# A change to a kernel

A Trainium2 kernel in raw Bass. Each change is traced through the code before it is run; then its result is given, and at the end why.

## The inputs

From the reference program:

~~~python
D_MODEL = 1024
BATCH = 1
SEQ = 256
DEPTH = 1
CHUNK = 64
Q_BLOCK = 128
SB_HEADS = 8
SB_HEAD_DIM = 64
SB_WIDTH = SB_HEADS * SB_HEAD_DIM
RW_HEADS = 8
RW_HEAD_DIM = 64
RW_WIDTH = RW_HEADS * RW_HEAD_DIM
W_LORA = 64
A_LORA = 64
G_LORA = 128
GN_EPS = RW_HEAD_DIM * 1e-5
N_BRANCH = 2
SB_COLS = 3 * SB_WIDTH
RW_COLS = 3 * RW_WIDTH + W_LORA + A_LORA + G_LORA
GATE_COLS = N_BRANCH * D_MODEL
IN_COLS = SB_COLS + RW_COLS + GATE_COLS
D_FF = ((8 * D_MODEL + 3 * 256 - 1) // (3 * 256)) * 256
RMS_EPS = 1e-6
D_MIX = D_MODEL
POOL_WIDTH = D_MIX // 4
POOL_WINDOWS = (2, 4, 8, 16)
N_POOL_GROUPS = len(POOL_WINDOWS)
POOL_GROUP_DIM = POOL_WIDTH // N_POOL_GROUPS
SSD_WIDTH = D_MIX - POOL_WIDTH
SSD_HEAD_DIM = 64
SSD_HEADS = SSD_WIDTH // SSD_HEAD_DIM
SSD_GROUPS = 4
SSD_HEADS_PER_GROUP = SSD_HEADS // SSD_GROUPS
SSD_STATE = 128
SSD_CONV = 4
SSD_CHUNK = 128
SSD_CONV_DIM = SSD_WIDTH + 2 * SSD_GROUPS * SSD_STATE
N_EXPERT_GROUPS = 4
EXPERTS_PER_GROUP = 8
TOP_K = 2
def setup_inputs(seed=0):
    out = dict(first_inputs(seed))
    for name, value in second_inputs(seed + 1).items():
        if name != "x":
            out[name + "_2"] = value
    return out
def setup_inputs(seed=0):
    import zlib
    import numpy as np
    out = dict(_drawn_inputs(seed))
    spreads = {}
    factors = {'lnx_b': 3.911, 'conv_b_2': 3.17, 'b_group_2': 8.0, 'b_router_2': 4.998, 'd_skip_2': 3.068}
    for name, (base, spread) in spreads.items():
        noise = np.random.default_rng([zlib.crc32(name.encode()), seed]).standard_normal(out[name].shape)
        drawn = base * np.exp(spread * noise) if base else spread * noise
        out[name] = __import__('jax').numpy.asarray(drawn.astype(out[name].dtype))
    for name, factor in factors.items():
        out[name] = (out[name] * factor).astype(out[name].dtype)
    return out
~~~

## The kernel

This version passes the check below. Parts that the changes do not touch are left out, as marked.

~~~python
import numpy as np
import concourse.bass as bass
from concourse import mybir
from contextlib import ExitStack
F32 = mybir.dt.float32
F32R = mybir.dt.float32r
U8 = mybir.dt.uint8
I32 = mybir.dt.int32
ALU = mybir.AluOpType
ACT = mybir.ActivationFunctionType
AX = mybir.AxisListType
P = 128
SEQ = 256
NT = SEQ // P
D = 1024
KD = D // P
HEADS = 8
DH = 64
WID = HEADS * DH
PAIRS = HEADS // 2
CH = 64
QUAD = 32
ROWS = 2 * QUAD
SB_COLS = 3 * WID
RW_COLS = 3 * WID + 256
FF = 2816
KF = FF // P
GN_EPS = DH * 1e-5
EPS = 1e-6
DECAY = -float(np.exp(-0.5))
GRP = 4
SH = 12
SR = SH // GRP
POOL = 256
SSD = 768
XBC = SSD + 2 * GRP * P
MX = XBC // P
WINDOWS = (2, 4, 8, 16)
EXPERTS = 32
EG = 4
EPG = EXPERTS // EG
EF = 512
KE = EF // P
BIG = 1e30
SLOT = 4096
CAP = 64
RING = 3
# ... lines 48 to 56 stand in the diff
        out[n] = (at, at + w)
        at += w
    return out, at
CONST, NCONST = const_layout()
def host_constants():
    c = np.zeros((P, NCONST), np.float32)
    i, j = np.arange(P)[:, None], np.arange(P)[None, :]
    same = (i // CH) == (j // CH)
    def put(name, v):
        a, b = CONST[name]
        c[:, a:b] = v
    put("ident", i == j)
    put("ones", 1.0)
    put("neg_suffix", -1.0 * (i >= j))
    put("neg_ones", -1.0)
    put("strict", i < j)
    r, t = i % CH, np.arange(CH)[None, :]
    put("gram_mask", np.concatenate([r < t, r <= t] * 2, axis=1))
    put("eye", r == t)
    put("head_block", same)
    put("head_mean", same / DH)
    put("scan_reset", (np.arange(SEQ) % CH != 0)[None, :])
    a, b = CONST["head_sum"]
    s = np.zeros((P, PAIRS, QUAD), np.float32)
    t = np.zeros((P, PAIRS, P), np.float32)
    for p in range(PAIRS):
        for h in range(2):
            s[h * DH:(h + 1) * DH, p, 2 * (p % 2) + h] = 1
            t[QUAD * (p // 2) + 2 * (p % 2) + h, p, h * DH:(h + 1) * DH] = 1
    c[:, a:b] = s.reshape(P, -1)
# ... lines 87 to 95 left out
def host_level_masks():
    i, j = np.arange(CH)[:, None], np.arange(CH)[None, :]
    m = np.zeros((P // CH, CH, 2, LEVELS, CH), np.float32)
# ... lines 99 to 187 left out
BUFFERS = [
    ("junk", D, MERGE, MIXED), ("first_junk", D, NORM1, NORM1), ("parrow", NPAR * P, NORM1, RW), ("g1", D, PREP, MIXED), ("g2", D, PREP, MOE),
    ("wua", WID, NORM1, RW), ("gup", WID, NORM1, RW), ("cb", KD * 32, NORM1, MIXED), ("npost", D, MERGE, POST1),
    ("xn0", NT * D, NORM1, NORM1), ("lvlf", 2 * LEVELS * CH, NORM1, RW),
# ... lines 192 to 200 left out
    ("modp", 2 * 512, TOKENS, GATES), ("gm", NT * HEADS * 4 * CH, WKV, WKV), ("dd", NT * HEADS * CH, WKV, WKV),
    ("ddT", NT * HEADS * CH, WKV, WKV), ("xx", NT * HEADS * CH, WKV, WKV), ("up", NT * HEADS * DH, WKV, WKV),
# ... lines 203 to 205 left out
    ("mo", NT * D, POST1, POST1), ("xn1", NT * D, POST1, FFN), ("fpost", D, FFN, DOWN),
# ... lines 207 to 211 left out
    ("mgh", KD * SEQ, MERGE, POST1), ("sil", 2 * SEQ, FFN, FFN), ("dno", NT * D, DOWN, DOWN),
    ("xn2", NT * D, DOWN, PROJ2),
# ... lines 214 to 221 left out
    ("xn3", NT * D, MIXED, MOE), *[(f"ew13_{n}", SLOT, MIXED, MOE) for n in range(2)],
# ... lines 223 to 225 left out
    ("xh", NT * D, MOE, MOE), ("one", 4 * P, MOE, MOE), ("onew", 4 * P, MOE, MOE), ("oneT", SEQ, MOE, MOE),
    *[(f"ew2_{n}", SLOT // 2, MIXED, MOE) for n in range(4)],
]
PLACED = {
# ... lines 230 to 240 left out
    "cum": 23552, "gates0": 23552, "hh1": 23552, "dno": 23552, "wp": 23552, "sz": 24064, "xh": 24064, "tmp": 24576,
# ... lines 242 to 255 left out
def build(nc, A, out):
    BANK = plan_banks()
    ctx = ExitStack()
    with ctx:
        sems = {}
        def S(name):
            if name not in sems:
                sems[name] = ctx.enter_context(nc.semaphore(name))
            return sems[name]
# ... lines 265 to 270 left out
        con = sb("con", [P, NCONST])
        lvl = sb("lvl", [P, 2 * LEVELS * CH], U8)
        parcol = sb("parcol", [P, PARBLOCK[-1]])
        xres = sb("xres", [P, NT, D])
# ... lines 275 to 281 left out
        bank = [ctx.enter_context(nc.psum_tensor(f"bank{b}", [P, 512], F32)) for b in range(8)]
        bank_full = [S(f"bank_full{b}") for b in range(8)]
        bank_free = [S(f"bank_free{b}") for b in range(8)]
        def K(name):
            a, b = CONST[name]
            return con[:, a:b]
        def par(name, n=0, w=1):
            return parcol[:, PARCOL[name] + n:PARCOL[name] + n + w]
        def lmask(lv, turned):
            m = lvl[:, (turned * LEVELS + lv) * CH:(turned * LEVELS + lv + 1) * CH]
            return m.unsqueeze(1).to_broadcast([P, 4, CH])
        at = [0]
        def tiny(w):
            at[0] += w
            assert at[0] <= 616
            return small[:, at[0] - w:at[0]]
        ss, ms, sd, rstd = ([tiny(4) for _ in range(7)] for _ in range(4))
        omu, total, pc, modc = tiny(14), tiny(16), tiny(16), tiny(48)
        wgr = tiny(KD * 36).rearrange("p (k e) -> p k e", k=KD)
        rbias, dtb, alog, dsk, csil = tiny(36), tiny(SH), tiny(SH), tiny(SH), tiny(KD)
        gss, gms, spare, b_perm, slot_gate = tiny(8), tiny(8), tiny(3), tiny(16), tiny(1)
        def B(name, *dims):
            a, b = where[name]
            ap = arena[:, a:b]
            if len(dims) == 1:
                return ap.rearrange("p (a b) -> p a b", a=dims[0])
            if len(dims) == 2:
                return ap.rearrange("p (a b c) -> p a b c", a=dims[0], b=dims[1])
            if len(dims) == 3:
                return ap.rearrange("p (a b c d) -> p a b c d", a=dims[0], b=dims[1], c=dims[2])
# ... lines 312 to 318 stand in the diff
            ("rT", 4), ("lora", 2), ("a", 4), ("lw", 4), ("kk", 4), ("cum", 4), ("qk", 8), ("v", NT)))
        nmr = B("nmr")
        kr = B("kr", PAIRS, NT, 2)
        az, rz = B("az", HEADS), B("rz", HEADS)
        vp, zb = B("vp", NT, HEADS), B("zb", NT, HEADS)
        btok, ktok = B("btok", NT), B("ktok", NT)
        modp = {c: (junk[:, 512 * (c % 2):512 * (c % 2) + 512] if c in ADA_LATE else B("modp", 2)[:, c % 2])
                for c in ADA_EARLY + ADA_LATE}
        gm, dd, ddT, xx, up, tk = (B(n, NT, HEADS) for n in ("gm", "dd", "ddT", "xx", "up", "tk"))
        phi, psi = B("phi", 2, PAIRS), B("psi", 3, PAIRS)
        ryT, yT, orw = B("ry", PAIRS), B("y", PAIRS), B("orw", PAIRS)
        gates = [B(f"gates{j // 4}", 4)[:, j % 4] for j in range(16)]
        mo, dno, fT, sil = B("mo", NT), B("dno", NT), B("fT", KF), B("sil", 2)
        hi, hi_rw = ([rounded(f"{b}_high{n}", [SLOT], "arena", where[f"{b}{n}"][0]) for n in range(3)] for b in ("hi", "hrw"))
        fh, fT_lo = (rounded(n, [KF, SEQ], "arena", where[b][0]) for n, b in (("f_high", "fh"), ("f_low", "fT")))
        hT_hi = {n: rounded(f"h{n}_high", [KD, SEQ], "arena", where[f"hh{n}"][0]) for n in (0, 1, 2, 3)}
        hT0_lo, hT3_lo = (rounded(f"h{n}_low", [KD, SEQ], "arena", where[f"hl{n}"][0]) for n in (0, 3))
        osb_hi, osb_lo, orw_hi, orw_lo = (rounded(n, [PAIRS, SEQ], "arena", where[b][0]) for n, b in (
            ("osb_high", "osbh"), ("osb_low", "osb"), ("orw_high", "orwh"), ("orw_low", "orw")))
        hT_lo, ring_lo = rounded("h_low", [KD, SEQ], "hT"), rounded("ring_low", [RING, SLOT], "ring")
        merged_hi = rounded("merged_high", [KD, SEQ], "arena", where["mgh"][0])
        merged_lo = [rounded(f"merged_low{n}", [4, SEQ], "arena", where[f"gates{n}"][0]) for n in range(2)]
        u, sz, xraw, xs, band = B("u", NT), B("sz", NT), B("xraw", MX), B("xs", MX), B("band", GRP)
        wp, dif = B("wp", 2), B("dif", 2)
        dtr, dtmp, da = (B(n, NT)[:, :, 0:SH] for n in ("dt", "dtmp", "da"))
        acs, ea = B("acs", 3), B("ea", 2)
        dec, cbm = B("dec", NT, SH), B("cbm", NT, GRP)
        xtok, btk, xc, xde, st, yo = B("xtok", NT), B("btk"), B("xc", NT), B("xde"), B("st"), B("yo")
        ys, ysq, mixT, gtmp = B("ys", NT), B("ysq", NT), B("mixT", KD), B("xn3")[:, 2 * EF:3 * EF]
        gated, mixed_junk = B("ysq")[:, 0:512], B("ysq")[:, 512:512 + D]
        sa, ac = B("sa", NT), B("ac", NT)
        acT = [B("acT", KE), B("xn3")[:, 0:EF].rearrange("p (f t) -> p f t", f=KE)]
        lg, gate, rs = B("lg", NT), B("gate", NT), B("rs")
        posq, gateq, onew, square_out = B("posq"), B("gateq"), B("onew", NT, 2), B("xh")[:, 0:D]
        hg = hT
        one, oneT = rounded("one_r", [NT, 2 * P], "arena", where["one"][0]), rounded("one_turned", [SEQ], "arena", where["oneT"][0])
        x_hi, x_lo = (rounded(n, [NT, D], "arena", where[b][0]) for n, b in (("x_high", "xh"), ("x_low", "xn3")))
# ... lines 356 to 361 stand in the diff
            b, turn = BANK[key]
            if turn:
                pe.wait_ge(bank_free[b], turn)
            return bank[b]
        def full(key):
            return bank_full[BANK[key][0]], 1
        def filled(eng, key):
            b, turn = BANK[key]
            eng.wait_ge(bank_full[b], turn + 1)
            return bank[b]
        def free(key):
            return bank_free[BANK[key][0]], 1
        def drained(eng, key):
            b, turn = BANK[key]
            eng.wait_ge(bank_free[b], turn + 1)
        def cols(w, c0, c1):
            return w[:, c0:c1].rearrange("(k p) c -> p k c", p=P)
        w_in, w_in2 = A["w_in"][0], A["w_in_2"][0]
        W = []
        def stream(key, parts, last):
            W.append((key, parts, last))
        for c in (3, 1, 0, 2):
            a, b = SB_COLS + c * 512, min(SB_COLS + c * 512 + 512, SB_COLS + RW_COLS)
            stream(("rw", c), [(0, cols(w_in, a, b))], ("rw", min(2 * c + 1, 6)))
        for c, last in enumerate((("qk", 1), ("qk", 3), ("v", 1))):
            stream(("sb", c), [(0, cols(w_in, c * 512, c * 512 + 512))], last)
        def gate_columns(c):
            a = SB_COLS + RW_COLS + c * 512
            stream(("gate", c), [(0, cols(w_in, a, a + 512))], ("ga", 2 * c + 1))
        gate_columns(0)
        def modulation(c):
            stream(("ada", c), [(0, cols(A["w_ada_2"][0], c * 512, c * 512 + 512))], ("ad", c))
# ... lines 394 to 397 left out
        stream("sb_out", [(0, cols(A["w_sb_out"][0], 0, D))], ("sem", "sb_used", 1))
        stream("rw_out", [(0, cols(A["w_rw_out"][0], 0, D))], ("mg", KD - 1))
        for n in range(2):
            stream(("wo", n), [(0, cols(A["w_o"][0], n * 512, n * 512 + 512))], ("mo", 1, n))
        for c in range(KF // 2):
            stream(("ff", c), [(0, cols(A["w_ffn_gate"][0], c * 256, c * 256 + 256)),
                               (2048, cols(A["w_ffn_up"][0], c * 256, c * 256 + 256))], ("ff", 2 * c + 1))
        DOWN_K = (0, 2, 6, 10, 14, 18, KF)
        n_down = len(DOWN_K) - 1
        for c in range(n_down):
            stream(("down", c), [(0, cols(A["w_ffn_down"][0][DOWN_K[c] * P:DOWN_K[c + 1] * P, :], 0, D))],
# ... lines 409 to 414 left out
        for n in range(2):
            stream(("out2", n), [(0, cols(A["w_out_2"][0], n * 512, n * 512 + 512))], ("mx", 1, n))
# ... lines 417 to 463 left out
        EP = EXPERTS // 2
# ... lines 465 to 469 left out
        w13s = [[x.rearrange("p (k c) -> p k c", k=4) for x in two]
                for two in ([base[:, n * SLOT:(n + 1) * SLOT] for n in range(2)], [B(f"ew13_{n}") for n in range(2)])]
        w2s = [[[base[:, 2 * SLOT + c * SLOT // 2:2 * SLOT + (c + 1) * SLOT // 2] for c in range(2)], [B(f"ew2_{4 + c}") for c in range(2)]],
               [[B(f"ew2_{2 * x + c}") for c in range(2)] for x in range(2)]]
        w2s = [[[c.rearrange("p (k c) -> p k c", k=2) for c in x] for x in q] for q in w2s]
        head_odd = B("ew13_2", 2)
# ... lines 476 to 479 left out
        w13_d = A["w13_2"][0].rearrange("e (p k) c -> p e k c", p=P)
        w2_d = A["w2_2"][0].rearrange("e (p k) c -> p e k c", p=P)
        x_tok = A["x"][0].rearrange("(i p) d -> p i d", p=P)
# ... lines 483 to 485 left out
        def _(sp):
            sp.dma_start(xres[:, :, :], x_tok).then_inc(S("x_in"), 16)
            def parameters(t):
                a = 0
                for name, r in PAR[t]:
                    src = A[name].rearrange("x y z -> (x y z)") if len(A[name].shape) == 3 else \
                        A[name].rearrange("x y -> (x y)")
# ... lines 493 to 495 left out
            sp.dma_start(con[:, 0:P], A["consts"][:, 0:P]).then_inc(S("ident_in"), 16)
            freed_by = {}
            def bcast(dst, src, n):
                return sp.dma_start(dst, src.partition_broadcast(P)).then_inc(S(n), 16)
            for n, (key, parts, last) in enumerate(W):
                r = n % RING
                if n == 2:
                    sp.dma_start(con[:, P:NCONST], A["consts"][:, P:NCONST]).then_inc(S("con_in"), 16)
                    for t in range(1, NPAR):
                        parameters(t)
                if n == 3:
                    sp.dma_start(wua[0:64, :], A["w_up"][0]).then_inc(S("small_in"), 16)
                    sp.dma_start(wua[64:128, :], A["a_up"][0]).then_inc(S("small_in"), 16)
                    sp.dma_start(gup[:, :], A["g_up"][0]).then_inc(S("small_in"), 16)
                    sp.dma_start(B("lvlf"), A["levels"]).then_inc(S("lvl_in"), 16)
                if key == ("ada", 3):
                    bcast(dtb, A["dt_bias_2"][0], "router_in")
                    sp.dma_start(wgr[:, :, 0:EG], A["w_group_2"][0].rearrange("(p k) c -> p k c", p=P)).then_inc(S("router_in"), 16)
                    sp.dma_start(wgr[:, :, EG:36], A["w_router_2"][0].rearrange("(p k) c -> p k c", p=P)).then_inc(S("router_in"), 16)
                    bcast(rbias[:, 0:EG], A["b_group_2"][0], "router_in")
                    bcast(rbias[:, EG:36], A["b_router_2"][0], "par2_in")
                    bcast(alog, A["a_log_2"][0], "par2_in")
                    bcast(dsk, A["d_skip_2"][0], "par2_in")
# ... lines 519 to 530 left out
                if key == ("ada", 0):
                    sp.wait_ge(S("bk_bar"), 1)
                    bcast(g1, A["b_ada_2"][0, 2 * D:3 * D], "gate_in")
                    bcast(g2, A["b_ada_2"][0, 5 * D:6 * D], "gate_in")
                    sp.dma_start(b_perm, A["b_ada_2"][0, 3 * D:5 * D].rearrange("(s p k) -> p s k", s=2, k=KD)
# ... lines 536 to 586 left out
            with sp.Fori(0, EP // 2 - 1 - LEADING // 2) as it:
# ... lines 588 to 595 left out
        def _(pe):
            mm = nc.tensor.matmul
            ident = K("ident")
            def keep_busy(ps, n):
                for _ in range(n):
                    mm(ps[:, 0:512], ident, con[:, 0:512], start=True, stop=True)
            def norm_transposes(s):
                for kk in range(4):
# ... lines 604 to 606 left out
                    for k2 in range(2):
                        for i in range(NT):
# ... lines 609 to 611 left out
                            last = nc.tensor.transpose(ps[:, (k2 * NT + i) * P:(k2 * NT + i + 1) * P],
                                                       xn[s][:, i, k * P:(k + 1) * P], ident)
# ... lines 614 to 663 left out
            def to_columns(t):
# ... lines 665 to 667 left out
                nc.tensor.transpose(ps[:, 0:rows], parrow[0:rows, t, :], ident[0:rows, 0:rows]).then_inc(*full(("par", t)))
# ... lines 669 to 793 left out
            def to_tokens(i):
                for a in range(4):
                    ps = write(pe, ("tok", i, a))
                    for p in range(PAIRS):
                        t = slice(i * P, (i + 1) * P)
                        src = (kr[:, p, i, 0, :], bT[:, p, t], kT[:, p, t], vT[:, p, t])[a]
                        last = nc.tensor.transpose(ps[:, p * P:(p + 1) * P], src, ident)
# ... lines 801 to 806 left out
            def later_weights(h, ps):
                mm(ps[:, 0:SEQ], K("neg_suffix"), rz[:, h, 0:SEQ], start=False, stop=False, skip_group_check=True)
                mm(ps[:, P:SEQ], K("neg_ones"), rz[:, h, SEQ:SEQ + P], start=False, stop=False, skip_group_check=True)
                mm(ps[:, SEQ:SEQ + P], K("neg_suffix"), rz[:, h, SEQ:SEQ + P], start=False, stop=True,
# ... lines 811 to 845 left out
            half = [slice(CH * c, CH * c + CH) for c in range(2)]
            both = [(i, q) for i in range(NT) for q in range(2)]
            CROSS = ((0, 0), (1, 1), (0, 1), (1, 0))
            def grams(i, q):
                ps = [write(pe, ("g", i, q, e)) for e in range(2)]
                for a in range(2):
                    p = 2 * q + a
                    for n, src in enumerate((bh, kh)):
                        for e, c in CROSS:
                            w = slice(4 * CH * a + 2 * CH * n, 4 * CH * a + 2 * CH * (n + 1))
                            last = mm(ps[e][half[c], w].rearrange("s (x t) -> s x t", x=2),
                                      src[half[e], p, i * P + CH * c:i * P + CH * (c + 1)],
# ... lines 858 to 860 left out
            def group(key, q, left, right, w=CH):
# ... lines 862 to 869 left out
            for i, q in both:
                for e in range(2):
                    drained(pe, ("g", i, q, e))
                group(("n", i, q), q, lambda h, r: gm[r, i, h, 0:CH], lambda h, r: K("eye")[r, :])
            for lv in range(1, LEVELS):
                for i, q in both:
# ... lines 876 to 881 left out
                    group(("x", i, lv, q), q, lambda h, r: gm[r, i, h, 0:CH], lambda h, r: dd[r, i, h, :])
# ... lines 883 to 891 left out
            for i, q in both:
                group(("w1", i, q), q, lambda h, r: gm[r, i, h, 2 * CH:3 * CH], lambda h, r: vp[r, i, h, :])
# ... lines 894 to 899 left out
            def at(p):
                return slice(p * CH, (p + 1) * CH)
            def ry_of(i):
# ... lines 903 to 905 left out
                for p in range(PAIRS):
                    for c, e in CROSS:
                        h = 2 * p + e
                        last = mm(ps[c][half[e], at(p)], tk[half[c], i, h, :], gm[half[c], i, h, CH:2 * CH], start=True, stop=True)
# ... lines 910 to 940 left out
            def y_inside(i):
                for c in range(2):
                    ps = write(pe, ("y", i, c))
                    for p in range(PAIRS):
                        for n in range(2):
                            for e in range(2):
                                h = 2 * p + e
                                left, n0 = ((up, CH), (vp, 3 * CH))[n]
                                last = mm(ps[half[e], at(p)], left[half[c], i, h, :], gm[half[c], i, h, n0:n0 + CH],
                                          start=(p == 0 and n == 0), stop=False, skip_group_check=True)
                    last.then_inc(*(full(("y", i, c)) if (i, c) == (0, 0) else (S("y_inside"), 1)))
            def y_before(k):
# ... lines 953 to 957 left out
                for p in range(PAIRS):
                    for r in half:
                        last = mm(ps[r, at(p)], psi[r, k - 1, p, :], ryT[r, p, k * CH:(k + 1) * CH], start=False,
# ... lines 961 to 1061 left out
            def tile_transposes(i):
                for c in range(4):
# ... lines 1064 to 1067 left out
                    for k2 in range(2):
                        k = 2 * c + k2
                        last = nc.tensor.transpose(ps[:, k2 * P:(k2 + 1) * P], xn[2][:, i, k * P:(k + 1) * P], ident)
# ... lines 1071 to 1145 left out
            def transposes(key, pairs):
                ps = write(pe, key)
                for c, src in pairs:
                    last = nc.tensor.transpose(ps[:, c * P:(c + 1) * P], src, ident)
# ... lines 1150 to 1202 left out
            def last_transposes(i):
                for c in range(4):
# ... lines 1205 to 1207 left out
                    for k2 in range(2):
                        k = 2 * c + k2
                        last = nc.tensor.transpose(ps[:, k2 * P:(k2 + 1) * P], xn[3][:, i, k * P:(k + 1) * P], ident)
# ... lines 1211 to 1228 left out
            for n, terms in enumerate(((("strict", 0),), (("ones", 0), ("strict", 1)), (("ones", 0), ("ones", 1)))):
# ... lines 1230 to 1239 left out
            def clear_sums():
                pe.wait_ge(S("zero"), 1)
                for b in range(4):
                    mm(bank[b][:, 0:512], rs[0:1, 0:1].to_broadcast([1, P]), con[0:1, 0:512], start=True, stop=False,
                       skip_group_check=True)
            def residual_sums():
                pe.wait_ge(S("x_new"), 6)
                for i in range(NT):
                    for n in range(2):
                        mm(bank[2 * i + n][:, 0:512], ident, xres[:, i, n * 512:(n + 1) * 512], start=True, stop=False,
                           skip_group_check=True)
            def gather(half, b0):
                for k in range(4 * half, 4 * half + 4):
# ... lines 1253 to 1257 left out
                    if k % 2:
                        last.then_inc(S("gathered"), 1)
# ... lines 1260 to 1277 left out
            def turn_ac(p):
                pe.wait_ge(S("ac"), p + 1)
                for f in range(KE):
                    last = nc.tensor.transpose(bank[6][:, f * P:(f + 1) * P], ac[:, 0, f * P:(f + 1) * P], ident)
                last.then_inc(S("turns"), 1)
            def turn_weights(q, quads):
                pe.wait_ge(S("onew"), quads)
                for i in range(NT):
                    last = nc.tensor.transpose(bank[7][:, i * P:(i + 1) * P], onew[:, i, q, :], ident)
                last.then_inc(S("w_turns"), 1)
            def expert_out(p, q, turn):
                pe.wait_ge(S("ac_turned"), p + 1)
                for c in range(KE // 2):
                    pe.wait_ge(w2_full[q][c], turn * 32 + 32)
                    for n in range(2):
                        for f in (2 * c, 2 * c + 1):
                            for x in range(2):
                                last = mm(both(4 + n, x), acT[0][:, f, x * CAP:(x + 1) * CAP],
                                          w2s[q][x][f // 2][:, f % 2, n * 512:(n + 1) * 512], start=(f == 0), stop=(f == KE - 1))
                        if c == KE // 2 - 1 and n == 0:
                            last.then_inc(S("y_first"), 1)
                    last.then_inc(S("w2_used"), 1)
            def combine(p):
                pe.wait_ge(S("y_low"), p * 2 + 2)
                pe.wait_ge(S("w_turned"), p + 1)
                for i in range(NT):
                    for n in range(2):
                        for y in (y_hi[n], y_lo[:, n, :]):
                            last = mm(bank[2 * i + n][:, 0:512], oneT[:, i * P:(i + 1) * P], y, start=False, stop=False,
                                      skip_group_check=True)
                    if isinstance(p, int) and p == EP - 1:
                        last.then_inc(S("summed"), 1)
            pe.wait_ge(S("x_split"), NT)
            pe.wait_ge(S("one"), 1)
            gather(0, 4)
            gather(1, 6)
            pe.wait_ge(S("crowded"), 1)
            many = pe.value_load(crowded[0:1, 0:1])
            with pe.If(many < 1):
                hidden(0, 0, 1)
                residual_sums()
                turn_ac(0)
                turn_weights(0, 1)
                expert_out(0, 0, 0)
                with pe.Fori(0, EP // 2 - 1) as it:
                    p = it * 2 + 1
                    hidden(p, 1, it + 1)
                    pe.wait_ge(S("one"), it + 2)
                    pe.wait_ge(S("y_slots"), p * 2)
                    gather(0, 4)
                    turn_ac(p)
                    combine(p - 1)
                    pe.wait_ge(S("hg"), it * 4 + 6)
                    gather(1, 4)
                    turn_weights(1, it + 1)
                    pe.wait_ge(S("hg"), it * 4 + 8)
                    expert_out(p, 1, it)
                    p = it * 2 + 2
                    hidden(p, 0, it + 2)
                    combine(p - 1)
                    turn_ac(p)
                    turn_weights(0, it + 2)
                    expert_out(p, 0, it + 1)
                hidden(EP - 1, 1, EP // 2)
                combine(EP - 2)
                turn_ac(EP - 1)
                turn_weights(1, EP // 2)
                expert_out(EP - 1, 1, EP // 2 - 1)
                keep_busy(bank[6], 3)
                combine(EP - 1)
            with pe.Else():
                clear_sums()
                with pe.Fori(0, EP // 2) as two:
                    for q in range(2):
# ... lines 1352 to 1356 left out
                        for x in range(2):
# ... lines 1358 to 1363 left out
                            for i in range(NT):
                                pe.wait_ge(S("act_out"), it * 4 + (2 * x + i + 1))
                                for f in range(KE):
                                    last = nc.tensor.transpose(bank[4 + 2 * i][:, f * P:(f + 1) * P],
                                                               ac[:, i, f * P:(f + 1) * P], ident)
# ... lines 1369 to 1381 left out
        def _(act):
            A_ = nc.scalar.activation
            def bcast(dst, src, n):
                return act.dma_start(dst, src.partition_broadcast(P)).then_inc(S(n), 16)
# ... lines 1386 to 1537 left out
            for lv in range(1, LEVELS):
                for i, q in both:
                    ps = filled(act, ("x", i, lv, q))
                    A_(xx[:, i, 4 * q:4 * q + 4, :], four(ps, CH), ACT.Copy).then_inc(*free(("x", i, lv, q)))
                ada_rows(ADA_EARLY[lv + 1])
            for i, q in both:
                ps = filled(act, ("w1", i, q))
                A_(zb[:, i, 4 * q:4 * q + 4, 0:DH], four(ps, CH), ACT.Copy).then_inc(*free(("w1", i, q)))
# ... lines 1546 to 1551 left out
            for i in range(NT):
                for c in range(2):
                    ps = filled(act, ("y", i, c))
                    t = i * P + CH * c
                    A_(yT[:, :, t:t + CH], four(ps, CH), ACT.Copy).then_inc(*free(("y", i, c)))
# ... lines 1557 to 1578 left out
            bcast(npost, A["norm_mix_post"][0], "npost_in")
# ... lines 1580 to 1588 left out
            bcast(fpost, A["norm_ffn_post"][0], "post_in")
# ... lines 1590 to 1642 left out
            act.dma_start(band, A["bands"].rearrange("p (g t) -> p g t", g=GRP)).then_inc(S("pool_in"), 16)
            for g in range(GRP):
                act.dma_start(wp[64 * (g % 2):64 * (g % 2) + 64, g // 2, :], A["w_pool_2"][0, g]).then_inc(S("pool_in"), 16)
# ... lines 1646 to 1702 left out
                    ada_rows(8)
                for a in range(2):
                    ps = filled(act, ("mt", i, a))
                    for c in range(4 if a == 0 else 2):
                        m = 4 * a + c
                        ins = A_(mixT[:, 2 + m, i * P:(i + 1) * P], ps[:, c * P:(c + 1) * P], ACT.Copy,
                                 scale=par("ssd_norm_w_2", m))
                    ins.then_inc(*free(("mt", i, a)))
            ada_rows(9)
            def last_root(i):
                act.wait_ge(S("x_new"), 4 + i + 1)
                next_square()
                A_(mixed_junk, xres[:, i, :], ACT.Square, accum_out=ss[5][:, i:i + 1]).then_inc(S("sq"), 1)
                act.wait_ge(S("tile_ms"), 2 * NT + i + 1)
                A_(sd[5][:, i:i + 1], ms[5][:, i:i + 1], ACT.Sqrt).then_inc(S("tile_sd"), 1)
            def last_columns(i):
                for c in (0, 2):
                    ps = filled(act, ("x5", i, c))
                    for k2 in range(2):
                        k = 2 * c + k2
                        ins = A_(hT[:, k, i * P:(i + 1) * P], ps[:, k2 * P:(k2 + 1) * P], ACT.Identity,
                                 scale=modc[:, 32 + k:33 + k], bias=modc[:, 24 + k:25 + k])
                    ins.then_inc(*free(("x5", i, c)))
            def x_high(i):
                act.wait_ge(S("xn"), 6 + i + 1)
                A_(x_hi[:, i, :], xn[3][:, i, :], ACT.Copy).then_inc(S("x_high"), 1)
            last_root(0)
            x_high(0)
            act.wait_ge(S("mod_last"), 1)
            last_columns(0)
# ... lines 1733 to 1738 stand in the diff
            A_(rtb[1][:, 0:NT], rtb[1][:, 0:NT], ACT.Exp).then_inc(S("v_exp"), 1)
            act.wait_ge(S("crowded"), 1)
            many = act.value_load(crowded[0:1, 0:1])
            with act.If(many < 1):
                def gathered(t, half, b):
                    act.wait_ge(S("gathered"), t * 4 + (2 * half + 1))
                    for k2 in range(2):
                        k = 4 * half + k2
                        ins = A_(hg[:, k, :], bank[b][:, k2 * SEQ:(k2 + 1) * SEQ], ACT.Identity, bias=modc[:, 24 + k:25 + k],
                                 scale=modc[:, 32 + k:33 + k])
                    ins.then_inc(S("hg"), 1)
                def silu(p):
                    act.wait_ge(S("w13_used"), p * 4 + 4)
                    A_(sa[:, 0, :], bank[6][:, :], ACT.Silu).then_inc(S("sa"), 1)
                def turned(p):
                    act.wait_ge(S("turns"), p + 1)
                    A_(acT[0][:, :, :], bank[6][:, :].rearrange("p (f t) -> p f t", f=KE), ACT.Copy).then_inc(S("ac_turned"), 1)
                def slots_out(p):
                    for n in range(2):
                        act.wait_ge(S("y_slots"), p * 2 + (n + 1))
                        A_(y_hi[n], y_out[:, n, :], ACT.Copy).then_inc(S("y_high"), 1)
                def pair(p):
                    silu(p)
                    turned(p)
                    slots_out(p)
                gathered(0, 0, 4)
                gathered(0, 1, 6)
                pair(0)
                with act.Fori(0, EP // 2 - 1) as it:
                    p = it * 2 + 1
                    silu(p)
                    gathered(it + 1, 0, 4)
                    turned(p)
# ... lines 1772 to 1783 stand in the diff
                            act.wait_ge(S("hidden"), it * 8 + (4 * x + 2 * i + 2))
                            A_(sa[:, i, :], bank[4 + 2 * i][:, :], ACT.Silu).then_inc(S("sa"), 1)
                        for i in range(NT):
                            act.wait_ge(S("turns"), it * 4 + (2 * x + i + 1))
                            A_(acT[i][:, :, :], bank[4 + 2 * i][:, :].rearrange("p (f t) -> p f t", f=KE), ACT.Copy
                               ).then_inc(S("turned"), 1)
            load_root(2)
            for i in range(NT):
                act.wait_ge(S("summed"), i + 1)
                for n in range(2):
                    next_square()
                    A_(square_out[:, 0:512], bank[2 * i + n][:, :], ACT.Square, accum_out=ss[6][:, 2 * i + n:2 * i + n + 1]
                       ).then_inc(S("sq"), 1)
                act.wait_ge(S("ms"), WHOLE_NORM[6] + i)
                A_(sd[6][:, i:i + 1], ms[6][:, i:i + 1], ACT.Sqrt).then_inc(S("sd"), 1)
            act.wait_ge(S("y_out"), 2 * NT)
            act.dma_start(out_tok[:, 1, 512:D], xres[:, 1, 512:D]).then_inc(S("stored"), 16)
        @block.gpsimd
        def _(pool):
            pool.wait_ge(S("csil"), 1)
            nc.gpsimd.tensor_copy(cb, csil.unsqueeze(2).to_broadcast([P, KD, 32])).then_inc(S("cb"), 1)
            strict = K("strict").unsqueeze(1).unsqueeze(1).to_broadcast([P, 4, 2, P])
            def diagonal(buf, half):
                return buf[:, 4 * half:4 * half + 4, :].rearrange("p h (b t) -> p h b t", b=3)[:, :, 0:3:2, :]
            pool.wait_ge(S("con_in"), 16)
            for half in range(2):
                pool.wait_ge(S("att_ln"), half + 1)
                hs = slice(4 * half, 4 * half + 4)
                nc.gpsimd.tensor_tensor(rz[:, hs, :], rz[:, hs, :], az[:, hs, :], ALU.add).then_inc(S("att_sum"), 1)
                pool.wait_ge(S("att_sum"), half + 1)
                nc.gpsimd.tensor_tensor(diagonal(rz, half), diagonal(rz, half), strict, ALU.mult).then_inc(S("att_sp"), 1)
            for half in range(2):
                pool.wait_ge(S("att_x"), half + 1)
                nc.gpsimd.tensor_tensor(diagonal(az, half), diagonal(az, half), strict, ALU.mult).then_inc(S("att_w"), 1)
            eye = K("eye").unsqueeze(1).to_broadcast([P, NT * HEADS, CH])
# ... lines 1819 to 1830 left out
        def _(dve):
# ... lines 1832 to 1840 left out
            def inverse_root(n, halves):
# ... lines 1842 to 1848 left out
                V.tensor_scalar(ms[n][:, 0:NT], src, 1.0 / D, EPS, ALU.mult, ALU.add).then_inc(S("ms"), 1)
# ... lines 1850 to 1921 left out
            for n, j in enumerate(RW_ORDER):
# ... lines 1923 to 1935 left out
                if j == 3:
# ... lines 1937 to 1943 left out
                    link(V.tensor_copy(lvl[:, :], B("lvlf")))
# ... lines 1945 to 1951 left out
                    ch = cum.rearrange("p m (c t) -> p m c t", t=CH)
                    tot = total.rearrange("p (m c) -> p m c", c=4)
                    V.tensor_copy(tot.unsqueeze(3), ch[:, :, :, CH - 1:CH])
# ... lines 1955 to 1990 left out
            V.tensor_tensor(ch, cast(tot.unsqueeze(3), P, 4, 4, CH), ch, ALU.subtract).then_inc(S("to_end"), 1)
# ... lines 1992 to 2020 left out
            def four(ps):
                return ps[:, 0:4 * CH].rearrange("p (h t) -> p h t", h=4)
# ... lines 2023 to 2036 left out
            gram_mask = cast(K("gram_mask").unsqueeze(1), P, 2, 4 * CH)
            for i, q in both:
                for e in range(2):
                    ps = filled(dve, ("g", i, q, e))
                    V.tensor_tensor(gm[:, i, 4 * q + e:4 * q + 4:2, :], ps[:, :].rearrange("p (a t) -> p a t", a=2), gram_mask,
# ... lines 2042 to 2044 left out
            for i, q in both:
# ... lines 2046 to 2050 left out
                V.copy_predicated(ddT[:, i, hs, :], lmask(0, 1), gm[:, i, hs, 0:CH]).then_inc(S("dt_first"), 1)
# ... lines 2052 to 2062 left out
            def ry_out(i):
                for c in range(2):
                    ps = filled(dve, ("ry", i, c))
                    t = i * P + CH * c
                    V.tensor_tensor(ryT[:, :, t:t + CH], four(ps), kr[:, :, i, 1, CH * c:CH * c + CH], ALU.add
# ... lines 2068 to 2071 left out
            def phi_out(k):
                ps = filled(dve, ("phi", k))
                for p in range(PAIRS):
                    ins = V.scalar_tensor_tensor(phi[:, k - 1, p, :], K("eye"), pc[:, 4 * p + k:4 * p + k + 1],
                                                 ps[:, p * CH:(p + 1) * CH], ALU.mult, ALU.add)
# ... lines 2077 to 2175 left out
            def post_mean(i):
                link(V.tensor_tensor(ms[3][:, i:i + 1], ss[3][:, 2 * i:2 * i + 1], ss[3][:, 2 * i + 1:2 * i + 2], ALU.add))
                V.tensor_scalar(ms[3][:, i:i + 1], ms[3][:, i:i + 1], 1.0 / D, EPS, ALU.mult, ALU.add).then_inc(S("tile_ms"), 1)
# ... lines 2179 to 2185 left out
            def normed(i):
                dve.wait_ge(S("sq"), squares + 3 * i + 3)
                V.tensor_scalar(ms[4][:, i:i + 1], ss[4][:, i:i + 1], 1.0 / D, EPS, ALU.mult, ALU.add).then_inc(S("tile_ms"), 1)
# ... lines 2189 to 2326 left out
            for i in range(NT):
# ... lines 2328 to 2348 left out
                V.tensor_scalar(ms[5][:, i:i + 1], ss[5][:, i:i + 1], 1.0 / D, EPS, ALU.mult, ALU.add).then_inc(S("tile_ms"), 1)
# ... lines 2350 to 2390 left out
            def by_pair(buf):
                return buf.rearrange("p (t i y) -> p i t y", t=EP // 2, i=NT)
            def pairs(buf):
                return buf.rearrange("p i (t y) -> p i t y", t=EP // 2)
            slot = K("slot").unsqueeze(1).to_broadcast([P, 4 * NT, CAP])
            def of_quad(buf, t):
                return buf[:, bass.ds(t * 8, 8)].unsqueeze(2).to_broadcast([P, 4 * NT, CAP])
            def by_slot(x):
                return x.rearrange("p (y s) -> p y s", s=CAP)
            one_flat = by_slot(one[:, :, :].rearrange("p i c -> p (i c)"))
            onew_flat = by_slot(onew.rearrange("p i q c -> p (i q c)"))
            ps = filled(dve, ("rk",))
            ranks = ps[:, 0:NT * EXPERTS].rearrange("p (i c) -> p i c", i=NT)
            for i in range(NT):
                link(V.scalar_tensor_tensor(by_pair(posq)[:, i], pairs(ranks)[:, i], 1.0, pairs(sel)[:, i], ALU.add, ALU.mult))
            most = rtb[7][:, 10:11]
            V.tensor_reduce(most, ps[:, NT * EXPERTS:(NT + 1) * EXPERTS], AX.X, ALU.max).then_inc(*free(("rk",)))
            V.tensor_tensor(one_flat, slot, of_quad(posq, 0), ALU.is_equal).then_inc(S("one"), 1)
            drained(dve, ("rk",))
            V.tensor_scalar(crowded[:, :], most, CAP + 0.5, None, ALU.is_gt).then_inc(S("crowded"), 1)
            dve.wait_ge(S("g_exp"), 1)
            link(V.tensor_reduce(gsum, ex_g, AX.X, ALU.add))
            dve.wait_ge(S("v_exp"), 1)
            link(V.scalar_tensor_tensor(top, rtb[1][:, 0:NT], 1.0, gsum, ALU.add, ALU.mult))
            link(V.reciprocal(top, top))
            link(V.tensor_tensor(hot2, hot2, cast(rtb[1][:, 0:NT].unsqueeze(2), P, NT, EXPERTS), ALU.mult))
            link(V.tensor_tensor(hot1, hot1, hot2, ALU.add))
            V.tensor_tensor(gate, hot1, cast(top.unsqueeze(2), P, NT, EXPERTS), ALU.mult).then_inc(S("gate"), 1)
            dve.wait_ge(S("gate"), 1)
            for i in range(NT):
                link(V.tensor_copy(by_pair(gateq)[:, i], pairs(gate)[:, i]))
            dve.wait_ge(S("crowded"), 1)
            many = dve.value_load(crowded[0:1, 0:1])
            def in_rows(x):
                return x.rearrange("s (q f) -> s q f", f=KE)
            def by_row(x):
                return x.rearrange("s (f q) -> s q f", f=KE)
            with dve.If(many < 1):
                def choose(t):
                    dve.wait_ge(S("gathered"), t * 4)
                    dve.wait_ge(S("onew"), t)
                    V.tensor_tensor(one_flat, slot, of_quad(posq, t), ALU.is_equal).then_inc(S("one"), 1)
                def weigh(t):
                    dve.wait_ge(S("one"), t + 1)
                    if not isinstance(t, int) or t > 0:
                        dve.wait_ge(S("w_turns"), t * 2)
                    V.tensor_tensor(onew_flat, one_flat.bitcast(F32), of_quad(gateq, t), ALU.mult).then_inc(S("onew"), 1)
                def gathered(t, half, b):
                    dve.wait_ge(S("gathered"), t * 4 + (2 * half + 2))
                    for k2 in range(2):
                        k = 4 * half + 2 + k2
                        ins = V.tensor_scalar(hg[:, k, :], bank[b][:, k2 * SEQ:(k2 + 1) * SEQ], modc[:, 32 + k:33 + k],
                                              modc[:, 24 + k:25 + k], ALU.mult, ALU.add)
                    ins.then_inc(S("hg"), 1)
                def activate(p):
                    dve.wait_ge(S("sa"), p + 1)
                    V.tensor_tensor(by_row(ac[:, 0, :]), in_rows(sa[:, 0, :]), in_rows(bank[7][:, :]), ALU.mult).then_inc(S("ac"), 1)
                def weights_turned(p):
                    dve.wait_ge(S("w_turns"), p + 1)
                    V.tensor_reduce(slot_gate, bank[7][:, 0:SEQ], AX.X, ALU.add)
                    V.tensor_scalar(oneT[:, :], bank[7][:, 0:SEQ], 0.0, None, ALU.is_gt).then_inc(S("w_turned"), 1)
                def slots_out(p):
                    dve.wait_ge(S("w_turned"), p + 1)
                    for n in range(2):
                        if n == 0:
                            dve.wait_ge(S("y_first"), p + 1)
                        else:
                            dve.wait_ge(S("w2_used"), p * 2 + 2)
                        V.scalar_tensor_tensor(y_out[:, n, :], bank[4 + n][:, :], slot_gate[:, 0:1], g2[:, n * 512:(n + 1) * 512],
                                               ALU.mult, ALU.mult).then_inc(S("y_slots"), 1)
# ... lines 2461 to 2467 left out
                gathered(0, 0, 5)
                gathered(0, 1, 7)
# ... lines 2470 to 2472 left out
                with dve.Fori(0, EP // 2 - 2) as it:
                    activate(it * 2 + 1)
                    gathered(it + 1, 0, 5)
                    gathered(it + 1, 1, 5)
# ... lines 2477 to 2481 left out
                activate(EP - 3)
                gathered(EP // 2 - 1, 0, 5)
                gathered(EP // 2 - 1, 1, 5)
                weights_turned(EP - 3)
                weigh(EP // 2 - 1)
                slots_out(EP - 3)
                pair(EP - 2)
                pair(EP - 1)
            with dve.Else():
                with dve.Fori(0, EP) as it:
# ... lines 2492 to 2496 left out
                dve.wait_ge(S("w2_used"), 2 * EP)
# ... lines 2498 to 2505 left out
            dve.wait_ge(S("fin_in"), 16)
            for i in range(NT):
# ... lines 2508 to 2510 left out
                V.tensor_scalar(ms[6][:, i:i + 1], ms[6][:, i:i + 1], 1.0 / D, EPS, ALU.mult, ALU.add).then_inc(S("ms"), 1)
                dve.wait_ge(S("sd"), WHOLE_NORM[6] + i)
                link(V.reciprocal(rstd[6][:, i:i + 1], sd[6][:, i:i + 1]))
                for n in range(2):
                    f = slice(512 * n, 512 * n + 512)
                    V.scalar_tensor_tensor(xres[:, i, f], bank[2 * i + n][:, :], rstd[6][:, i:i + 1], fin[:, f], ALU.mult, ALU.mult
# ... lines 2517 to 2522 left out
def kernel(**inputs):
# ... lines 2524 to 2536 left out
    args["final_norm_w"] = args["final_norm_w_2"]
    out = nc.dram_tensor("out", (1, SEQ, D), _mybir.dt.from_np(_np.dtype("float32")), kind="ExternalOutput").ap()
# ... lines 2539 to 2541 left out
~~~

## The check

Each version is built for the chip and then run in the instruction-level simulator with its race detector on. The run must end, and the outputs must be finite and agree with the reference within bounds. A version can fail by a data race, a semaphore race, a deadlock, NaN or inf, wrong values, a read of memory that it has not written, or a refusal by the build. The simulator fills memory that was never written with NaN and refuses most reads of bytes that still belong to an earlier tile.

## Change 1, to the kernel above

~~~diff
--- before.py
+++ after.py
@@ -48,9 +48,10 @@
 LEVELS = 6
 NPAR = 3
 def const_layout():
-    names = [("ident", P), ("ones", P), ("neg_suffix", P), ("neg_ones", P), ("strict", P), ("gram_mask", 4 * CH),
+    names = [("ident", P), ("ones", P), ("strict", P), ("gram_mask", 4 * CH),
              ("head_block", P), ("head_mean", P), ("scan_reset", SEQ), ("head_sum", PAIRS * QUAD),
              ("head_spread", PAIRS * P), ("causal", P), ("after", P), ("thirty_second", P),
+             ("neg_suffix", P), ("neg_ones", P),
              ("rev_group", NT * EG), ("rev_expert", NT * EXPERTS), ("slot", CAP), ("eye", CH)]
     at, out = 0, {}
     for n, w in names:
@@ -312,7 +313,6 @@
             return ap
         junk, first_junk, parrow, cb = B("junk"), B("first_junk"), B("parrow", NPAR), B("cb", KD)
         g1, g2, wua, gup, npost, fpost = (B(n) for n in ("g1", "g2", "wua", "gup", "npost", "fpost"))
-        fin = B("xh")[:, D:2 * D]
         xn = [B(f"xn{n}", NT) for n in range(4)]
         osb, gT, bon, tmp, bh, kh, kT, vT, bT = (B(n, 4) for n in ("osb", "gT", "bon", "tmp", "bh", "kh", "kT", "vT", "b"))
         rT, lora, aT, lw, kkT, cum, qk, vtok = (B(n, d) for n, d in (
@@ -356,6 +356,7 @@
         y_hi = [rounded(f"y_high{n}", [512], "arena", where[b][0] + EF)[:, :] for n, b in enumerate(("sa", "ac"))]
         a = CONST["gram_mask"][0]
         y_out = con[:, a:a + D].rearrange("p (n c) -> p n c", n=2)
+        fin = con[:, a + D:a + 2 * D]
         y_lo = rounded("y_low", [2, 512], "con", a)
         rtb = [B("rt", 8)[:, n] for n in range(8)]
         def write(pe, key):
@@ -1733,6 +1734,7 @@
             last_root(1)
             last_columns(1)
             x_high(1)
+            bcast(fin, A["final_norm_w"], "fin_in")
             act.wait_ge(S("g_shift"), 1)
             A_(rtb[0][:, 0:NT * EG], rtb[0][:, 0:NT * EG], ACT.Exp).then_inc(S("g_exp"), 1)
             act.wait_ge(S("v_gap"), 1)
@@ -1772,12 +1774,8 @@
                     gathered(it + 1, 1, 4)
                     slots_out(p)
                     pair(it * 2 + 2)
-                act.wait_ge(S("gathered"), 2 * EP)
-                bcast(fin, A["final_norm_w"], "fin_in")
                 pair(EP - 1)
             with act.Else():
-                act.wait_ge(S("gathered"), 4)
-                bcast(fin, A["final_norm_w"], "fin_in")
                 with act.Fori(0, EP) as it:
                     for x in range(2):
                         for i in range(NT):
~~~

### Trace

1. The hunks.
   - Hunk 1 moves `neg_suffix` and `neg_ones` in the `con` layout from behind `ones` to behind `thirty_second`.
   - Hunk 2 drops `fin` from `xh[:, D:2*D]`.
   - Hunk 3 sets `fin = con[:, a + D:a + 2 * D]`, with a = start of `gram_mask`. `y_out` and `y_lo` also start at a.
   - Hunk 4 adds the `fin` broadcast DMA on act after `x_high(1)`, incrementing `fin_in`.
   - Hunk 5 removes both old broadcasts and their `gathered` waits.

2. New columns of `con`: ident 0-128, ones 128-256, strict 256-384, gram_mask 384-640, head_block 640-768, head_mean 768-896, scan_reset 896-1152, head_sum 1152-1280, head_spread 1280-1792, causal 1792-1920, after 1920-2048, thirty_second 2048-2176, neg_suffix 2176-2304, neg_ones 2304-2432, rev_group 2432-2440, rev_expert 2440-2504, slot 2504-2568, eye 2568-2632. The total is unchanged, so SBUF does not grow. The host fills by name through `CONST`, so named values follow the move.

3. With a = 384, `y_out` and `y_lo` are 384-1408 and `fin` is 1408-2432. Does `fin` damage the router constants? It ends exactly where `rev_group` begins; `slot`, `strict` and `ones` also lie outside. No named late constant that is printed in use falls inside `fin`.

4. Is the `fin` DMA early for its old readers? Those bytes hold part of head_spread, causal, after, thirty_second, neg_suffix and neg_ones. `later_weights` on PE reads the last two during attention. Act reaches the DMA only after `x_new`, `filled` on ("x5", 1, c), and `xn` at 8, all behind the output projection of the second layer. PE matmuls complete in program order, and the x5 transposes come after the attention ones. The uses of causal, after and thirty_second are in unprinted lines; nothing printed puts one after this point.

5. Is `fin` complete when read? DVE has `dve.wait_ge(S("fin_in"), 16)` before its last loop, and one DMA adds 16 on whichever branch is taken. The removed waits protected `xh` as gather input; `fin` no longer lies there. `pair(EP - 1)` on act keeps its own waits on `w13_used`, `turns` and `y_slots`. This closes.

6. `y_out` itself moved down by 256 columns: formerly a = 128*5 = 640, now 384. Which reads go by raw column number instead of by name? `keep_busy` does: `mm(ps[:, 0:512], ident, con[:, 0:512], ...)`. `clear_sums` does too: `con[0:1, 0:512]`. Formerly 0-512 held five constants' worth less one and stopped 128 columns short of `y_out`. Now 384-512 is both in that read and in the first 128 columns of `y_out[:, 0, :]` and `y_lo[:, 0, :]`.

7. When does a `keep_busy` meet a write there? The end of the uncrowded PE branch is `expert_out(EP - 1, 1, EP // 2 - 1)`, then `keep_busy(bank[6], 3)`, then `combine(EP - 1)`. EP = 16. In `expert_out` at c = 1, n = 0 the last matmul increments `y_first` to 16. Four more matmuls for n = 1 follow, then `w2_used` reaches 32, then three keep-busy matmuls, each reading columns 0-512.

8. On DVE, `slots_out(15)` waits for `w_turned` at 16 and for `y_first` at 16, then writes `y_out[:, 0, :]`, columns 384-896. `w_turned` 16 needs `w_turns` 16, which PE increments before that `expert_out`. So DVE may write while PE is still in the n = 1 matmuls or in `keep_busy`. Does any wait order the two? `keep_busy` increments nothing and waits for nothing. PE's next wait is in `combine`: `pe.wait_ge(S("y_low"), p * 2 + 2)`, which follows the reads. DVE has no wait on PE later than `y_first` for n = 0, and `w2_used` for n = 1 is also signalled before `keep_busy`. Later writes of `y_lo` at the same columns are likewise unordered against it. The skill's overview warns that engines run in parallel unless a semaphore stands between them, and that unsynced access is a hazard. This is a write-read overlap on 128 columns of all partitions.

9. Values: the keep-busy product goes to bank 6, which no later printed reader on this branch takes, so numbers stay right; only the race is left. Bank 6's previous reader `turned(15)` is behind `ac_turned`, waited for in `expert_out`.

10. The other branch: `clear_sums` runs before the crowded loop and multiplies by `rs`; no printed line of that branch writes `y_out`. Which branch the inputs take depends on routing counts; 256 tokens times 2 over 32 experts averages 16 against CAP = 64, though the enlarged biases leave some doubt. Early `keep_busy` calls precede all `y_out` writes.

11. Forecast: the `fin` move itself appears ordered, but sliding `y_out` under the raw read `con[:, 0:512]` leaves PE's final `keep_busy` unordered with DVE's `slots_out(EP - 1)`. The race detector should report a data race on `con` columns 384-512 whenever the uncrowded branch runs.

Verdict before the run: it fails with a data race (chance of passing: 8 in 100).

### Result

The version failed with a data race.

~~~text
RaceCondition: Single-core race (core 0)
WRITE(con) without proper synchronization with prior op READ(con) which is PE instruction #5447, but this WRITE is only synchronized with PE instructions through #5441.
Prior Instruction I-5876 :  PE Matmult out=[dt.float32@bank6_set:[[512, 128], [1, 512]]] in=[dt.float32@con_set:[[2632, 128], [1, 512]], dt.float32@con_set:[[2632, 128], [1, 128]]] start_tensor_calc=True stop_tensor_calc=True tile_size=(128, 128) tile_position=(0, 0) 
Current Instruction I-8408 : DVE TensorScalarPtr wait:S[y_first]>=16 out=[dt.float32@con_set+384:[[2632, 128], [1, 512]]] in=[dt.float32@bank4_set:[[512, 128], [1, 512]], dt.float32@small_set+609:[[616, 128], [1, 1]], dt.float32@arena_set+26624:[[33152, 128], [1, 512]]] op0=AluOpType.mult reverse0=False op1=AluOpType.mult reverse1=False apply_transpose=False is_tensor_scalar_addr=False is_scalar_tensor_tensor=True is_tensor_tensor_scan=False negate_second_output=False  update:S[y_slots]++1
~~~

## Trying a fix

Steps 6 to 8 found it. PE #5447 is a `keep_busy` matmul into bank 6 reading `con` 0-512; I-8408 is `slots_out(15)` writing from column 384, having waited only for `y_first` at 16, hence #5441. The read must end at 384.

~~~diff
--- before.py
+++ after.py
@@ -600,5 +600,5 @@
             def keep_busy(ps, n):
                 for _ in range(n):
-                    mm(ps[:, 0:512], ident, con[:, 0:512], start=True, stop=True)
+                    mm(ps[:, 0:384], ident, con[:, 0:384], start=True, stop=True)
             def norm_transposes(s):
                 for kk in range(4):
~~~

Each `keep_busy` now reads only `ident`, `ones` and `strict`, and `y_out` and `y_lo` start at 384, so the pair no longer overlaps. Layout and semaphore counts stay. `clear_sums` keeps its 512 columns and stands in the branch that writes no printed `y_out`. The remaining risks are a left-out reader that needs columns 384-512 of a warm-up bank, and a second raw read of `con`; both seem unlikely. Chance of passing: 88 in 100.

The patched version passed the check.

The pass confirms that with `keep_busy` ending at column 384 no race is left in the branch that ran; it was not run on a chip. The patch cures the fault and adds no wait. It gives up the last quarter of each dummy matmul's width and keeps the whole `fin` move. `clear_sums` still reads `con[0:1, 0:512]`. The "unlikely" risks were a guess at left-out lines.

## Why change 1 failed

The rule comes from the message: a write must be synchronized with earlier reads of the same bytes. What protected these lines before was the layout, not a semaphore: with `gram_mask` at 640, the raw read ended 128 columns short of `y_out`.

On a chip (not run) the race is real, but the product goes to bank 6, which no later printed line of that branch reads, so by the printed code only the checker objects.

The trace in hindsight. The forecast was right. Steps 6 to 8 decided it, and they hold.

Step 10's doubt about the branch is settled: the uncrowded one ran. Its "Early `keep_busy` calls precede all `y_out` writes" rests on left-out lines, as do step 8's remark on `y_lo` and step 4's on `causal`, `after` and `thirty_second`. The patched version's pass supports the new place and the early broadcast of `fin` through to the end of the uncrowded branch. Step 9, on the values of the failing version staying right, is not shown by any run.

To carry over. When a constant table is reordered and a scratch buffer is placed by one of its offsets, recompute the offset and compare it with every read by raw column number, including dummy matmuls whose results nobody uses.
